# A change to a kernel

A Trainium2 kernel in raw Bass. Each change is traced through the code before it is run; then its result is given, and at the end why.

## The inputs

From the reference program:

~~~python
D_MODEL = 1024
BATCH = 1
SEQ = 1024
DEPTH = 1
DEC_BATCH = 1
DEC_SEQ = 256
PAST_LEN = 128
ATTN_WIDTH = D_MODEL // 2
RWKV_WIDTH = D_MODEL - ATTN_WIDTH
ATTN_HEADS = 4
ATTN_QK_DIM = ATTN_WIDTH // (2 * ATTN_HEADS)
ATTN_V_DIM = 2 * ATTN_QK_DIM
RWKV_HEAD = 64
RWKV_HEADS = RWKV_WIDTH // RWKV_HEAD
DECAY_LORA = 32
AAA_LORA = 32
GATE_LORA = 96
ATTN_COLS = 3 * ATTN_WIDTH
RWKV_COLS = 3 * RWKV_WIDTH + 2 * DECAY_LORA + 2 * AAA_LORA + GATE_LORA
IN_COLS = ATTN_COLS + RWKV_COLS
RWKV_SPLITS = tuple(int(s) for s in np.cumsum([RWKV_WIDTH] * 3 + [DECAY_LORA] * 2 + [AAA_LORA] * 2 + [GATE_LORA])[:-1])
N_EXPERTS = 16
EXPERT_FF = 2 * D_MODEL
CAPACITY_FACTOR = 2
Q_BLOCK = 128
NORM_EPS = 1e-6
GN_EPS = 64e-5
kernel_name = 'hybrid_diffattn_rwkv7_ec_encoder'
_drawn_inputs = setup_inputs
def setup_inputs(seed: int = 0) -> dict:
    key = jax.random.key(seed)
    ks = jax.random.split(key, 32)
    nrm = lambda i, shape, s: jax.random.normal(ks[i], shape, jnp.float32) * s
    L = DEPTH
    return {
        'x_prompt': nrm(0, (BATCH, SEQ, D_MODEL), 1.0),
        'x_sample': nrm(1, (DEC_BATCH, DEC_SEQ, D_MODEL), 1.0),
        'norm1_g': 1.0 + nrm(2, (L, D_MODEL), 0.02),
        'w_in': nrm(3, (L, D_MODEL, IN_COLS), D_MODEL ** -0.5),
        'lambda_qk': nrm(4, (L, 4, ATTN_QK_DIM), 0.1),
        'subln_g': 1.0 + nrm(5, (L, ATTN_V_DIM), 0.02),
        'shift_mu': jax.random.uniform(ks[6], (L, 2, RWKV_COLS), jnp.float32, 0.0, 0.5),
        'w0': jax.random.uniform(ks[7], (L, 2, RWKV_WIDTH), jnp.float32, -6.0, -0.5),
        'w2': nrm(8, (L, 2, DECAY_LORA, RWKV_WIDTH), 0.1 * DECAY_LORA ** -0.5),
        'a0': nrm(9, (L, 2, RWKV_WIDTH), 0.1),
        'a2': nrm(10, (L, 2, AAA_LORA, RWKV_WIDTH), 0.1 * AAA_LORA ** -0.5),
        'g2': nrm(11, (L, GATE_LORA, RWKV_WIDTH), GATE_LORA ** -0.5),
        'k_k': 0.85 + nrm(12, (L, RWKV_WIDTH), 0.02),
        'k_a': 1.0 + nrm(13, (L, RWKV_WIDTH), 0.02),
        'r_k': nrm(14, (L, RWKV_HEADS, RWKV_HEAD), 0.1),
        'lnx_w': 1.0 + nrm(15, (L, RWKV_WIDTH), 0.02),
        'lnx_b': nrm(16, (L, RWKV_WIDTH), 0.02),
        'w_out': nrm(17, (L, D_MODEL, D_MODEL), D_MODEL ** -0.5),
        'norm2_g': 1.0 + nrm(18, (L, D_MODEL), 0.02),
        'w_router': nrm(19, (L, D_MODEL, N_EXPERTS), D_MODEL ** -0.5),
        'w_gate': nrm(20, (L, N_EXPERTS, D_MODEL, EXPERT_FF), D_MODEL ** -0.5),
        'w_up': nrm(21, (L, N_EXPERTS, D_MODEL, EXPERT_FF), D_MODEL ** -0.5),
        'w_down': nrm(22, (L, N_EXPERTS, EXPERT_FF, D_MODEL), EXPERT_FF ** -0.5),
        'final_g': 1.0 + nrm(23, (D_MODEL,), 0.02),
    }
def setup_inputs(seed=0):
    import zlib
    import numpy as np
    out = dict(_drawn_inputs(seed))
    spreads = {}
    factors = {'lambda_qk': 5.417,
     'subln_g': 3.793,
     'w2': 8.0,
     'a0': 3.12,
     'a2': 3.612,
     'k_k': 5.205,
     'k_a': 4.886,
     'lnx_w': 4.621,
     'lnx_b': 7.245,
     'norm2_g': 4.31,
     'final_g': 2.903}
    for name, (base, spread) in spreads.items():
        noise = np.random.default_rng([zlib.crc32(name.encode()), seed]).standard_normal(out[name].shape)
        drawn = base * np.exp(spread * noise) if base else spread * noise
        out[name] = __import__('jax').numpy.asarray(drawn.astype(out[name].dtype))
    for name, factor in factors.items():
        out[name] = (out[name] * factor).astype(out[name].dtype)
    return out
~~~

## The kernel

This version passes the check below. Parts that the changes do not touch are left out, as marked.

~~~python
import math
from contextlib import ExitStack
import concourse.bass as bass
from concourse import mybir
import numpy as np
P = 128
D = 1024
KD = D // P
T0, T1 = 1024, 256
NT = T0 + T1
NTT = NT // P
HEADS_A = 4
AW = 512
RW = 512
RT = RW // P
# ... lines 16 to 19 left out
C = 64
NE = 16
FF = 2048
CAP0, CAP1 = 2 * T0 // NE, 2 * T1 // NE
SLOTS = CAP0 + CAP1
# ... lines 25 to 31 stand in the diff
P_MU = 0
P_W0 = P_MU + 2 * ZT
# ... lines 34 to 40 left out
BIAS_W = T0 + T0 - P
def build(nc, tokens, gains, sub_g, w_in, lam_qk, par, w2, a2, g2, w_out, w_router,
          w_gate, w_up, w_down, c_bias, c_mask, out):
# ... lines 44 to 52 left out
    with ExitStack() as ctx:
        def sb(name, shape, dt=F32):
            return ctx.enter_context(nc.sbuf_tensor(name, shape, dt))
# ... lines 56 to 63 stand in the diff
        small = sb("small", [P, 64])
        subg = sb("subg", [P, P])
        restart = sb("restart", [P, 2 * RT * C])
        g2s = sb("g2s", [GATE, RW])
        lamr = sb("lamr", [P, 384])
        arena = sb("arena", [P, 48140])
        def at(off, *dims):
            n = int(np.prod(dims))
            v = arena[:, off:off + n]
            if len(dims) == 1:
                return v
            if len(dims) == 2:
                return v.rearrange("p (a b) -> p a b", b=dims[1])
            if len(dims) == 3:
                return v.rearrange("p (a b c) -> p a b c", b=dims[1], c=dims[2])
            return v.rearrange("p (a b c d) -> p a b c d", b=dims[1], c=dims[2], d=dims[3])
        F16 = mybir.dt.float16
        W_SCALE = 256.0
        Q_SCALE = 0.125
        PRODUCTS = ((0, 0), (0, 1), (1, 0))
        A_, B_, C_, D_ = 0, 10240, 20480, 25600
        E_ = D_ + ZT * NT
# ... lines 86 to 101 left out
        ps = ctx.enter_context(nc.psum_tensor("ps", [P, 8 * 512], F32))
        carry = sb("carry", [P, 4])
        def bank(b, n=512):
            return ps[:, b * 512:b * 512 + n]
        sems = {}
        def sem(name):
            sems[name] = ctx.enter_context(nc.semaphore(name))
            return sems[name]
        consts_in = sem("consts_in")
        tables_in = sem("tables_in")
# ... lines 112 to 130 left out
        with nc.Block() as block:
            @block.sync
            def _(sp):
                sp.dma_start(ident[:, :], c_mask[:, 0:P]).then_inc(consts_in, 16)
# ... lines 135 to 146 left out
                sp.dma_start(onesbd[:, :], c_mask[:, P:2 * P]).then_inc(tables_in, 16)
# ... lines 148 to 155 stand in the diff
                        sp.wait_ge(w_in_split, 2 * j + b)
# ... lines 157 to 174 left out
            def _(act):
                act.wait_ge(eps_ready, 1)
                def pair(j):
                    for b in range(2):
# ... lines 179 to 181 left out
                        act.activation(small[:, 2 + b:3 + b], small[:, b:b + 1], ACT.Sqrt,
                                       bias=cst[:, 0:1], scale=1.0 / D).then_inc(rms_ready, 1)
# ... lines 184 to 190 left out
                def keep_v(j):
                    for b in range(2):
                        act.wait_ge(v_psum, 2 * j + b + 1)
                        act.activation(vt[:, ds(2 * j + b, 1), :].rearrange("p a b -> p (a b)"),
                                       bank(4 + b), ACT.Copy, scale=1.0 / W_SCALE).then_inc(v_ready, 1)
                def weights_hi(n, b):
                    act.wait_ge(w_in_in[b], 16 * n + 16)
                    act.activation(wb2[:, b, 0], wraw[b], ACT.Copy, scale=W_SCALE).then_inc(w_in_hi, 1)
                pair(0)
                act.wait_ge(wv_in, 16)
                act.activation(wv2[:, 0], wv, ACT.Copy, scale=W_SCALE).then_inc(w_in_hi, 1)
# ... lines 202 to 207 left out
                with act.Fori(0, ZT // 2) as j:
                    for b in range(2):
# ... lines 210 to 214 left out
                        act.activation(zpad[:, b, 2 + T0:2 + NT], ps[:, b * 2048 + T0:b * 2048 + NT],
                                       ACT.Copy, scale=1.0 / W_SCALE).then_inc(proj_out, 1)
                def keep_qk(j, b, more):
# ... lines 218 to 220 left out
                    act.activation(qk[:, 2 * j + b, :], ps[:, b * 2048:b * 2048 + NT], ACT.Copy,
                                   scale=(Q_SCALE if 2 * j + b < HEADS_A else 1.0) / W_SCALE).then_inc(proj_out, 1)
# ... lines 223 to 226 left out
            def _(v):
                v.memset(cst[:, 0:1], NORM_EPS)
                v.memset(carry[:, :], 0.0)
                v.memset(cst[:, 1:2], GN_EPS).then_inc(eps_ready, 1)
# ... lines 231 to 371 left out
        with nc.Block() as block:
# ... lines 373 to 392 left out
            def _(pe):
                pe.wait_ge(tables_in, 5 * 16)
# ... lines 395 to 414 left out
            def _(act):
# ... lines 416 to 419 left out
                for n, (what, f, d, _) in enumerate(items):
# ... lines 421 to 428 left out
                    else:
# ... lines 430 to 434 left out
                        else:
                            first = P_W0 if what == "sig" else P_A0
                            act.activation(oba[:, a % 2], src, ACT.Sigmoid,
                                           bias=pars[:, first + RT * d + f:first + RT * d + f + 1])
# ... lines 439 to 441 left out
            def _(v):
                v.memset(loraw, 0.0).then_inc(loraw_zero, 1)
                v.wait_ge(tables_in, 5 * 16)
# ... lines 445 to 448 left out
                v.tensor_reduce(small[:, 16:18], lamr[:, 256:384].rearrange("p (a b) -> p a b", b=64),
                                AX, ALU.add).then_inc(lam_dot, 1)
# ... lines 451 to 486 left out
        bias = [at(E_ + 2 * KD * P, BIAS_W)] + [at(A_ + 4096 + h * BIAS_W, BIAS_W) for h in range(HEADS_A - 1)]
# ... lines 488 to 496 left out
        NR = 5
# ... lines 498 to 512 left out
        with nc.Block() as block:
# ... lines 514 to 568 left out
            def _(act):
                def probs(u):
                    n = units[u][2]
                    for m in range(2):
                        act.wait_ge(scores_read, 2 * u + m + 1)
                        act.activation(sc[:, u % 2, m, 0:n], sc[:, u % 2, m, 0:n], ACT.Exp,
                                       bias=srow[:, u % NR, m:m + 1],
# ... lines 576 to 598 left out
                act.activation(ostat[:, 1], ostat[:, 0], ACT.Sqrt, bias=cst[:, 0:1],
                               scale=1.0 / P).then_inc(act_small, 1)
                for g, (h, u, w) in enumerate(TAIL):
                    act.wait_ge(oT_psum, g + 1)
                    act.copy(qk[:, h, u * P:(u + w) * P], bank(g % 4, w * P)).then_inc(oT_read, 1)
            @block.vector
            def _(v):
# ... lines 606 to 621 left out
                def difference(u):
# ... lines 623 to 631 left out
                    v.scalar_tensor_tensor(pd[:, u % 2, 0:n], sc[:, u % 2, 1, 0:n], r[:, 5:6],
                                           sc[:, u % 2, 0, 0:n], ALU.mult, ALU.add).then_inc(pd_ready, 1)
# ... lines 634 to 648 left out
                                               ALU.mult, ALU.mult).then_inc(on_ready, 1)
        yacc = at(B_ + RT * NT, RT, NT)
# ... lines 651 to 657 stand in the diff
        ext = [at(o2 + d * 5 * W, 5, W) for d in range(2)]
        o2 += 10 * W
        ar = [[at(o2 + (2 * d + b) * 2 * W, NI, 2, C) for b in range(2)] for d in range(2)]
        o2 += 8 * W
        bt = [at(o2 + d * W, NI, C) for d in range(2)]
        o2 += 2 * W
        kt = [at(o2 + d * W, NI, C) for d in range(2)]
# ... lines 665 to 691 stand in the diff
        assert o1 <= B_
        state = [sb(f"state{d}", [P, RT, C]) for d in range(2)]
        eb = sb("eb", [P, 2, 2, NI])
# ... lines 695 to 698 left out
        cum_ready = [sem(f"cum_ready{d}") for d in range(2)]
# ... lines 700 to 706 stand in the diff
        tok_read = [sem(f"tok_read{d}") for d in range(2)]
        inv_ready = [sem(f"inv_ready{d}") for d in range(2)]
        ax_psum = [sem(f"ax_psum{d}") for d in range(2)]
        prod_ready = [sem(f"prod_ready{d}") for d in range(2)]
        xax_psum = [sem(f"xax_psum{d}") for d in range(2)]
        state_ready = [sem(f"state_ready{d}") for d in range(2)]
        invT_final = [sem(f"invT_final{d}") for d in range(2)]
        g_psum = [sem(f"g_psum{d}") for d in range(2)]
        u_psum = [sem(f"u_psum{d}") for d in range(2)]
# ... lines 716 to 718 left out
        NPR = NL + 4
        TOKENS = {2: ((0, 0), (1, 0)), 3: ((0, 1), (1, 1)), 4: ((0, 2), (1, 2))}
        assert NL == 5
# ... lines 722 to 727 left out
        def place(d, c):
# ... lines 729 to 741 stand in the diff
                for g in range(NG):
# ... lines 743 to 750 left out
                    for d in range(2):
# ... lines 752 to 754 left out
                        sp.dma_start(flat(vb[d]).rearrange("p (a b) -> p a b", b=2 * C),
                                     feat[F_V:F_V + RT, :, first:first + 2 * C].rearrange("t p n -> p t n")
# ... lines 757 to 773 stand in the diff
                def at_bank(d, b, i, w=C):
                    o = (4 * d + b) * 512 + i * w
                    return ps[:, o:o + w]
# ... lines 777 to 782 stand in the diff
                        ins = pe.matmul(out[h], lhsT[h], ident[h, h], start=True, stop=True)
                    return ins
                def step(g):
                    par = g % 2
                    for b, x in ((0, bt), (2, kt)):
                        for d in range(2):
# ... lines 789 to 792 left out
                            for i in range(NI):
                                ins = heads(at_bank(d, b + i // 4, i % 4, 2 * C), x[d][:, i],
# ... lines 795 to 815 stand in the diff
                            x = (vb, bt, kt)[q][dt]
                            for i in range(NI):
                                ins = turned(at_bank(dt, 3, i), x[:, i])
                            ins.then_inc(tok_psum[dt], 1)
# ... lines 820 to 831 stand in the diff
                            pe.wait_ge(state_ready[d], 2 * g + c + 1)
                            if c == 0:
                                pe.wait_ge(tok_read[d], NTOK * (g + 1))
                            for f in range(RT):
                                i = 2 * f + place(d, c)
                                heads(at_bank(d, 3, f), ar[d][par][:, i, 0], state[d][:, f], stop=False)
                                ins = heads(at_bank(d, 3, f), km[d][:, i, 0], tokv[d][:, i], start=False)
                            ins.then_inc(g_psum[d], 1)
                        for d in range(2):
# ... lines 841 to 846 stand in the diff
                        for d in range(2):
                            for f in range(RT):
                                i = 2 * f + place(d, c)
                                heads(at_bank(d, 1, f), state[d][:, f], ar[d][par][:, i, 1], stop=False)
# ... lines 851 to 857 stand in the diff
                for g in range(NG):
                    step(g)
            @block.scalar
            def _(act):
                def decays(g, d):
                    cum, exc = ext[d][:, 0], cin[d][:, 3]
                    act.wait_ge(cum_ready[d], g + 1)
                    for slot, src, sign in (((1, exc, 1), (2, cum, -1)) if d == 0 else ((1, exc, -1), (2, exc, 1))):
                        act.activation(ext[d][:, slot], src, ACT.Exp, scale=sign * DECAY)
                    act.activation(eb[:, g % 2, d, :].unsqueeze(2),
                                   cum.rearrange("p (a b) -> p a b", b=C)[:, :, C - 1:C],
                                   ACT.Exp, scale=DECAY)
                    act.drain()
# ... lines 871 to 883 stand in the diff
                                     bank(4 * dt + 3)).then_inc(tok_read[dt], 1)
                    for c in range(2):
                        for d in range(2):
                            act.wait_ge(g_psum[d], 2 * g + c + 1)
                            act.copy(flat(gu[d]), bank(4 * d + 3, RT * C)).then_inc(prod_ready[d], 1)
                        for d in range(2):
                            act.wait_ge(u_psum[d], 2 * g + c + 1)
                            act.copy(flat(gu[d]), bank(4 * d, RT * C)).then_inc(prod_ready[d], 1)
# ... lines 892 to 900 left out
            def _(v):
# ... lines 902 to 909 left out
                def rates(g, d, part):
# ... lines 911 to 915 left out
                    elif part == 1:
                        v.scalar_tensor_tensor(
                            t2.rearrange("p (a b) -> p a b", b=2 * C), ic_.rearrange("p (a b) -> p a b", b=2 * C), -1.0,
                            pars[:, P_KA:P_KA + RT].unsqueeze(2).broadcast_to([P, RT, 2 * C]), ALU.add, ALU.mult)
                    else:
                        v.scalar_tensor_tensor(t2, t2, 1.0, k_, ALU.add, ALU.mult)
                def blocks(g, d):
                    r_, kk_ = cin[d][:, 0], cin[d][:, 2]
                    ea, er = (ext[d][:, 1 - d], ext[d][:, d])
                    ebk, t1, t2 = (ext[d][:, q] for q in range(2, 5))
                    par = g % 2
                    v.wait_ge(exp_ready[d], g + 1)
                    v.scalar_tensor_tensor(ar[d][par][:, :, 0], items(kk_), -1.0, items(ea), ALU.mult, ALU.mult)
                    v.tensor_tensor(ar[d][par][:, :, 1], items(r_), items(er), ALU.mult)
                    if g:
                        v.wait_ge(tok_psum[d], NTOK * g)
                    v.tensor_tensor(flat(bt[d]), t1, ebk, ALU.mult)
# ... lines 933 to 969 stand in the diff
                        if more:
                            for d in range(2):
                                if c == 0:
                                    running(g + 1, d)
                                else:
                                    blocks(g + 1, d)
                        for d in range(2):
                            v.wait_ge(y_psum[d], 2 * g + c + 1)
                            v.tensor_copy(carry[0:1, 0:1], carry[0:1, 1:2])
                            v.tensor_tensor(flat(state[d][:, :, :]), flat(state[d][:, :, :]),
                                            bank(4 * d + 2, RT * C), ALU.add)
                            first = tokens_of(g, d) + place(d, c) * C
                            y = yacc[:, :, first:first + C]
                            v.tensor_tensor(y, y, bank(4 * d + 1, RT * C).rearrange("p (a b) -> p a b", b=C), ALU.add)
                            v.drain().then_inc(y_read[d], 1)
                            if c == 1 and (not more or STEPS[g + 1][2] == 0):
                                if more:
                                    v.memset(flat(state[d][:, :, :]), 0.0)
                            else:
                                gn, cn = (g, c) if d == 0 else (g + c, 1 - c)
                                e = eb[:, gn % 2, d, :].rearrange("p (a b) -> p a b", b=2)
                                e = e[:, :, place(d, cn):place(d, cn) + 1]
# ... lines 992 to 998 stand in the diff
                    running(0, d)
# ... lines 1000 to 1003 left out
                for d in range(2):
                    v.drain().then_inc(state_ready[d], 1)
                    blocks(0, d)
# ... lines 1007 to 1029 left out
        HALF = T0 // 2
        aff = at(o_aff, HALF)[0:NROW]
        flip = at(o_aff + HALF, P)
# ... lines 1033 to 1049 left out
        with nc.Block() as block:
            @block.sync
            def _(sp):
# ... lines 1053 to 1055 left out
                    sp.dma_start(wo_raw[:, RT * b:RT * b + RT], w_out[RT * b * P:(RT * b + RT) * P]
                                 .rearrange("(k p) n -> p k n", p=P)).then_inc(wo_in[b], 16)
# ... lines 1058 to 1064 stand in the diff
                pool.wait_ge(post_in, 32)
                for f in range(RT - 1):
# ... lines 1067 to 1104 left out
            def _(act):
# ... lines 1106 to 1108 left out
                def root(f):
# ... lines 1110 to 1112 left out
                    act.activation(rstd[:, f % 2].rearrange("p a b -> p (a b)"),
                                   bank(3 + 4 * (f % 2), 2 * NTT), ACT.Sqrt, bias=cst[:, 1:2],
                                   scale=1.0 / C).then_inc(std_ready, 1)
                def weights_hi(first, end):
                    act.wait_ge(wo_in[first // RT], 16)
                    for k in range(first, end):
                        if k >= 2:
                            act.wait_ge(wo_lo, k - 1)
                        act.activation(wo2[:, k, 0], wo_raw[:, k], ACT.Copy, scale=W_SCALE).then_inc(wo_hi, 1)
# ... lines 1122 to 1133 left out
            def _(v):
                def centre(f):
                    v.wait_ge(sum_psum, f + 1)
                    v.scalar_tensor_tensor(yacc[:, f], ps[:, 0:NT], -1.0 / C, yacc[:, f],
                                           ALU.mult, ALU.add).then_inc(centred, 1)
# ... lines 1139 to 1142 left out
                def normed(f):
# ... lines 1144 to 1150 left out
                    v.scalar_tensor_tensor(y, y, pars[:, P_LB + f:P_LB + f + 1], bonus[:, f],
                                           ALU.add, ALU.add).then_inc(normed_ready, 1)
# ... lines 1153 to 1183 left out
        rms6_ready = sem("rms6_ready")
        h6_ready = sem("h6_ready")
# ... lines 1186 to 1193 left out
        def weight_chunk(k, e):
            if k < 16:
                w, rows, cols = (w_gate, w_up)[k // 2 % 2], k % 2 * (D // 2), k // 4 * 512
# ... lines 1197 to 1200 left out
        with nc.Block() as block:
            @block.sync
            def _(sp):
                for k in range(AHEAD):
                    sp.dma_start(slot(k), weight_chunk(k, 0)).then_inc(w_in_ring[k], 16)
                def store(j, b):
# ... lines 1207 to 1209 left out
                    sp.wait_ge(h6_ready, 2 * j + b + 1)
# ... lines 1211 to 1231 left out
            def _(pe):
                pe.drain().then_inc(out_psum, 2)
                pe.wait_ge(tables_in, 8 * 16)
# ... lines 1235 to 1241 left out
                def turn(t, b):
                    pe.wait_ge(h6_ready, t + 1)
# ... lines 1244 to 1276 left out
            def _(act):
                act.drain().then_inc(logit_read, 1)
                def root(t, b):
# ... lines 1280 to 1282 left out
                    act.activation(small[:, 2 + b:3 + b], small[:, b:b + 1], ACT.Sqrt,
                                   bias=cst[:, 0:1], scale=1.0 / D).then_inc(rms6_ready, 1)
                def keep(t, b):
# ... lines 1286 to 1289 left out
                    act.copy(logit[:, ds(t, 1)].rearrange("p a b -> p (a b)"),
                             bank(6, NE)).then_inc(logit_read, 1)
# ... lines 1292 to 1306 left out
            def _(v):
# ... lines 1308 to 1314 left out
                v.wait_ge(tables_in, 8 * 16)
                with v.Fori(0, NTT // 2) as j:
                    for b in range(2):
                        v.wait_ge(out_psum, 2 * j + b + 3)
                        v.wait_ge(x6_in[b], 16 * j + 16)
                        v.scalar_tensor_tensor(x6[:, b], ps[:, b * 1024:(b + 1) * 1024], 1.0 / W_SCALE,
                                               x6[:, b], ALU.mult, ALU.add).then_inc(x2_ready, 1)
                        v.wait_ge(rms6_ready, 2 * j + b + 1)
# ... lines 1323 to 1325 left out
                        v.scalar_tensor_tensor(h6[:, b], x6[:, b], small[:, 4 + b:5 + b], g2n,
                                               ALU.mult, ALU.mult).then_inc(h6_ready, 1)
# ... lines 1328 to 1391 left out
        with nc.Block() as block:
# ... lines 1393 to 1406 left out
            def _(pool):
# ... lines 1408 to 1416 left out
                def add_rows(e):
# ... lines 1418 to 1420 left out
                    for g, (src, n) in enumerate(((ye, CAP0), (ys, CAP1))):
                        pool.indirect_dma_start(resid[:, :],
                                                bass.IndirectOffsetOnAxis(ap=icol[0:n, 1, g:g + 1], axis=0),
                                                src[0:n], None, compute_op=ALU.add).then_inc(added, 16)
# ... lines 1425 to 1435 left out
            def _(pe):
# ... lines 1437 to 1442 left out
                pe.matmul(bank(1, 2 * NE), flip, picked[:, :, 32:32 + NE], start=True, stop=True).then_inc(vi_psum, 1)
# ... lines 1444 to 1503 left out
            def _(act):
                def hi(k, e, pieces):
                    for q in pieces:
                        if q == 0:
                            act.wait_ge(w_in_ring[k % RING], 16 * (NK // RING) * e + 16 * (k // RING + 1))
                        act.activation(split[k % SPLIT][:, q * PW:(q + 1) * PW], ring[k % RING][:, q * PW:(q + 1) * PW],
                                       ACT.Copy, scale=W_SCALE).then_inc(w_hi, 1)
# ... lines 1511 to 1522 left out
                def expert(e, last):
                    for n in range(NFT):
                        act.wait_ge(gu_psum, NFT * e + (n + 1))
                        act.wait_ge(hid_ready, NFT * e + (n + 1))
                        act.activation(sil[:, n % 2], ps[:, (n % 2) * 512:(n % 2) * 512 + SLOTS],
                                       ACT.Silu, scale=1.0 / W_SCALE).then_inc(silu_ready, 1)
# ... lines 1529 to 1541 left out
                    act.activation(ys[0:CAP1], ys[0:CAP1], ACT.Copy, scale=gate_e[0:CAP1, 1:2]).then_inc(y_gated, 1)
# ... lines 1543 to 1552 left out
            def _(v):
# ... lines 1554 to 1627 left out
                v.tensor_tensor(isel[:, 0, 0:NE], which[:, 1], ps[:, 512 + NE:512 + 2 * NE], ALU.add)
# ... lines 1629 to 1642 left out
        gf = at(D_ + 4 * D, D)
        jf = at(D_ + 5 * D, D)
# ... lines 1645 to 1652 stand in the diff
            def _(sp):
                for b in range(NTT // 2):
                    sp.dma_start(xf[:, 2 * b:2 * b + 2], resid[2 * b * P:(2 * b + 2) * P, :]
                                 .rearrange("(t p) n -> p t n", p=P)).then_inc(XF[b][0], 16)
# ... lines 1657 to 1663 stand in the diff
            def _(act):
                for t in range(NTT):
                    act.wait_ge(XF[t // 2][0], XF[t // 2][1] + 16)
# ... lines 1667 to 1682 stand in the diff
    cols = [row == col, block]
    row, col = row % C, np.arange(C)[None, :]
# ... lines 1685 to 1695 stand in the diff
    import concourse.bacc as bacc
    from concourse.bass_utils import run_bass_kernel_spmd
    x = {k: np.asarray(v) for k, v in inputs.items()}
    def tiles(a, n):
        a = a.reshape(-1, a.shape[-1])
        full = np.zeros((a.shape[0], n * P), np.float32)
        full[:, :a.shape[1]] = a
        return full.reshape(-1, P).T
    par = np.concatenate([tiles(x["shift_mu"][0], ZT)] + [tiles(x[k][0], RT) for k in ("w0", "a0")]
                         + [tiles(x[k][0].reshape(1, RW), RT) for k in ("k_k", "k_a", "r_k", "lnx_w", "lnx_b")], axis=1)
    dist = np.abs(np.arange(P)[:, None] - (np.arange(BIAS_W)[None, :] - (T0 - P))).astype(np.float32)
    arrays = {
        "tokens": np.concatenate([x["x_prompt"][0], x["x_sample"][0]], axis=0),
        "gains": np.stack([x["norm1_g"][0], x["norm2_g"][0], x["final_g"]]),
# ... lines 1710 to 1728 left out
~~~

## The check

Each version is built for the chip and then run in the instruction-level simulator with its race detector on. The run must end, and the outputs must be finite and agree with the reference within bounds. A version can fail by a data race, a semaphore race, a deadlock, NaN or inf, wrong values, a read of memory that it has not written, or a refusal by the build. The simulator fills memory that was never written with NaN and refuses most reads of bytes that still belong to an earlier tile.

## Change 1, to the kernel above

~~~diff
--- before.py
+++ after.py
@@ -25,7 +25,9 @@
 LAMBDA_INIT = 0.8 - 0.6 * math.exp(-0.3 * 0)
 NORM_EPS, GN_EPS = 1e-6, 64e-5
 DECAY = -math.exp(-0.5)
-LEVELS = (1, 2, 4, 8, 16, 32)
+LEVELS = (1, 2, 4, 8, 16)
+HB = C // 2
+N_LVL = 2 * len(LEVELS) + 1
 CHUNKS = ((0, 512), (512, 512), (1024, 256))
 F_R, F_K, F_V, F_KK, F_SIG, F_IC, F_BONUS, F_GATE = 0, 4, 8, 12, 16, 24, 32, 36
 N_FEAT = 40
@@ -56,8 +58,7 @@
         ident = sb("ident", [P, P])
         onesbd = sb("onesbd", [P, P])
         causal = sb("causal", [P, 2, 2 * C])
-        lvl = sb("lvl", [P, 2, len(LEVELS), C])
-        ident2 = sb("ident2", [P, C])
+        lvl = sb("lvl", [P, N_LVL, HB])
         pars = sb("pars", [P, N_PAR])
         muc = sb("muc", [P, ZT])
         cst = sb("cst", [P, 4])
@@ -148,8 +149,8 @@
                 sp.dma_start(subg[:, :], sub_g.partition_broadcast(P)).then_inc(tables_in, 16)
                 sp.dma_start(causal[:, :, :].rearrange("p a b -> p (a b)"),
                              c_mask[:, 2 * P:2 * P + 4 * C]).then_inc(tables_in, 16)
-                sp.dma_start(lvl[:, :, :, :].rearrange("p a b c -> p (a b c)"),
-                             c_mask[:, 2 * P + 4 * C:2 * P + (4 + 2 * len(LEVELS)) * C]).then_inc(tables_in, 16)
+                sp.dma_start(lvl[:, :, :].rearrange("p a b -> p (a b)"),
+                             c_mask[:, 2 * P + 4 * C:2 * P + 4 * C + N_LVL * HB]).then_inc(tables_in, 16)
                 sp.dma_start(lamr[:, 0:256], lam_qk.partition_broadcast(P)).then_inc(tables_in, 16)
                 with sp.Fori(1, (ZT - 2) // 2) as j:
                     for b in range(2):
@@ -651,7 +652,8 @@
         R1, R2 = A_, C_
         NI = 2 * RT
         W = NI * C
-        NL = len(LEVELS) - 1
+        WH = NI * HB
+        NL = len(LEVELS)
         o2 = R2
         cin = [at(o2 + d * 5 * W, 5, W) for d in range(2)]
         o2 += 10 * W
@@ -665,27 +667,31 @@
         o2 += 2 * W
         vb = [at(o2 + d * W, NI, C) for d in range(2)]
         o2 += 2 * W
-        bm = [at(o2 + d * 2 * W, NI, 2, C) for d in range(2)]
-        o2 += 4 * W
+        bm = [at(o2 + d * W, NI, C) for d in range(2)]
+        o2 += 2 * W
         km = [at(o2 + d * 2 * W, NI, 2, C) for d in range(2)]
         o2 += 4 * W
-        inv = [at(o2 + d * W, NI, C) for d in range(2)]
-        o2 += 2 * W
         invT = [at(o2 + d * W, NI, C) for d in range(2)]
         o2 += 2 * W
-        prod_a = at(o2, 2 * (NL - 1), NI, C)
-        o2 += 2 * (NL - 1) * W
+        pair_diag = [at(o2 + d * WH, NI, HB) for d in range(2)]
+        o2 += 2 * WH
+        pair_off = [at(o2 + d * WH, NI, HB) for d in range(2)]
+        o2 += 2 * WH
+        inv = [at(o2 + d * WH, NI, HB) for d in range(2)]
+        o2 += 2 * WH
+        invT_diag = [at(o2 + d * WH, NI, HB) for d in range(2)]
+        o2 += 2 * WH
+        prods = at(o2, 2 * NL, NI, HB)
+        o2 += 2 * NL * WH
         assert o2 <= E_ + 2 * KD * P + 2 * (NT + 3)
         o1 = R1
-        alv = [at(o1 + d * NL * W, NL, NI, C) for d in range(2)]
-        o1 += 2 * NL * W
+        alv = [at(o1 + d * (NL - 1) * WH, NL - 1, NI, HB) for d in range(2)]
+        o1 += 2 * (NL - 1) * WH
         tokb = [at(o1 + d * W, NI, C) for d in range(2)]
         o1 += 2 * W
         tokk = [at(o1 + d * W, NI, C) for d in range(2)]
         o1 += 2 * W
         tokv = [at(o1 + d * W, NI, C) for d in range(2)]
-        o1 += 2 * W
-        prod_b = at(o1, 2, NI, C)
         o1 += 2 * W
         gu = [at(o1 + d * RT * C, RT, C) for d in range(2)]
         o1 += 2 * RT * C
@@ -700,7 +706,9 @@
         exp_ready = [sem(f"exp_ready{d}") for d in range(2)]
         bd_ready = [sem(f"bd_ready{d}") for d in range(2)]
         pairs_psum = [sem(f"pairs_psum{d}") for d in range(2)]
+        diag_read = [sem(f"diag_read{d}") for d in range(2)]
         masks_ready = [sem(f"masks_ready{d}") for d in range(2)]
+        diag_kept = [sem(f"diag_kept{d}") for d in range(2)]
         first_psum = [sem(f"first_psum{d}") for d in range(2)]
         lvl_masked = [sem(f"lvl_masked{d}") for d in range(2)]
         tok_psum = [sem(f"tok_psum{d}") for d in range(2)]
@@ -729,13 +737,23 @@
             return c if d == 0 else 1 - c
         def flat(x):
             return x.rearrange("p a b -> p (a b)")
+        Q = [slice(HB * q, HB * q + HB) for q in range(4)]
+        def early(d, h):
+            return 2 * h + d
+        def late(d, h):
+            return 2 * h + 1 - d
         def prod(d, l):
-            return prod_a[:, 2 * (l - 1) + d] if l < NL else prod_b[:, d]
+            return prods[:, 2 * (l - 1) + d]
         def half_of(x, l, second):
             m = LEVELS[l]
             return x.rearrange("p (a w b) -> p a w b", w=2, b=m)[:, :, int(second)]
         def packed(x, l):
             return x.rearrange("p (a b) -> p a b", b=LEVELS[l])
+        def pair_banks(d, b):
+            return ps[:, (4 * d + b) * 512:(4 * d + b + 2) * 512]
+        def pair_block(d, q, s):
+            x = pair_banks(d, 0)[Q[q]].rearrange("p (a w b) -> p a w b", w=2, b=C)
+            return x[:, :, 0, s * HB:(s + 1) * HB]
         with nc.Block() as block:
             @block.sync
             def _(sp):
@@ -757,17 +775,29 @@
                                      ).then_inc(vb_in[d], 16)
             @block.gpsimd
             def _(pool):
-                pool.memset(prod_a.rearrange("p l a b -> p (l a b)"), 0.0)
-                pool.memset(prod_b.rearrange("p l a b -> p (l a b)"), 0.0)
+                pool.memset(prods.rearrange("p l a b -> p (l a b)"), 0.0)
+                for d in range(2):
+                    pool.memset(flat(invT[d]), 0.0)
                 pool.memset(yacc.rearrange("p a b -> p (a b)"), 0.0).then_inc(zeroed, 1)
+                def masked(g, d, levels):
+                    pool.wait_ge(diag_read[d], g + 1)
+                    for l in levels:
+                        pool.tensor_tensor(alv[d][:, l - 1], pair_diag[d],
+                                           lvl[:, NL * d + l:NL * d + l + 1, :].broadcast_to([P, NI, HB]),
+                                           ALU.mult).then_inc(lvl_masked[d], 1)
+                def keep_diag(g, d):
+                    pool.wait_ge(inv_ready[d], NL * g + NL)
+                    if g:
+                        pool.wait_ge(u_psum[d], 2 * g)
+                    for q in range(4):
+                        ins = pool.tensor_copy(invT[d][Q[q], :, q % 2 * HB:(q % 2 + 1) * HB], invT_diag[d][Q[q]])
+                    ins.then_inc(diag_kept[d], 1)
                 for g in range(NG):
-                    for levels in ((1,), range(2, NL + 1)):
+                    for levels in ((1,), range(2, NL)):
                         for d in range(2):
-                            pool.wait_ge(masks_ready[d], 3 * g + 2)
-                            for l in levels:
-                                pool.tensor_tensor(alv[d][:, l - 1], bm[d][:, :, 0],
-                                                   lvl[:, d, l:l + 1, :].broadcast_to([P, NI, C]),
-                                                   ALU.mult).then_inc(lvl_masked[d], 1)
+                            masked(g, d, levels)
+                    for d in range(2):
+                        keep_diag(g, d)
             @block.tensor
             def _(pe):
                 H = (slice(0, C), slice(C, 2 * C))
@@ -777,6 +807,14 @@
                 def heads(out, lhsT, rhs, start=True, stop=True):
                     for h in H:
                         ins = pe.matmul(out[h], lhsT[h], rhs[h], start=start, stop=stop)
+                    return ins
+                def blocks(out, lhsT, rhs):
+                    for q in Q:
+                        ins = pe.matmul(out[q], lhsT[q], rhs[q], start=True, stop=True)
+                    return ins
+                def blocks_turned(out, lhsT):
+                    for q in Q:
+                        ins = pe.matmul(out[q], lhsT[q], ident[q, q], start=True, stop=True)
                     return ins
                 def turned(out, lhsT):
                     for h in H:
@@ -795,21 +833,28 @@
                                             ar[d][par][:, i].rearrange("p a b -> p (a b)"))
                             ins.then_inc(pairs_psum[d], 1)
                     for d in range(2):
-                        pe.wait_ge(masks_ready[d], 3 * g + 2)
+                        pe.wait_ge(masks_ready[d], 2 * g + 1)
                         for i in range(NI):
-                            ins = turned(at_bank(d, 0, i), invT[d][:, i])
+                            ins = blocks_turned(at_bank(d, 0, i, HB), invT_diag[d][:, i])
                         ins.then_inc(first_psum[d], 1)
                     for l in range(1, NL + 1):
                         for d in range(2):
                             pe.wait_ge(inv_ready[d], NL * g + l)
-                            pe.wait_ge(lvl_masked[d], NL * g + l)
+                            if l < NL:
+                                pe.wait_ge(lvl_masked[d], (NL - 1) * g + l)
                             for i in range(NI):
-                                ins = heads(packed(at_bank(d, 0, i, C // 2), l), alv[d][:, l - 1, i],
-                                            half_of(inv[d][:, i], l, d == 1))
+                                if l < NL:
+                                    ins = blocks(packed(at_bank(d, 0, i, HB // 2), l), alv[d][:, l - 1, i],
+                                                 half_of(inv[d][:, i], l, d == 1))
+                                else:
+                                    for h in range(2):
+                                        e, t = Q[early(d, h)], Q[late(d, h)]
+                                        ins = pe.matmul(at_bank(d, 0, i, HB)[t], pair_off[d][e, i], inv[d][e, i],
+                                                        start=True, stop=True)
                             ins.then_inc(ax_psum[d], 1)
                         for dt, q in TOKENS.get(l, ()):
                             if q == 0:
-                                pe.wait_ge(masks_ready[dt], 3 * g + 3)
+                                pe.wait_ge(masks_ready[dt], 2 * g + 2)
                                 pe.wait_ge(vb_in[dt], 16 * g + 16)
                             else:
                                 pe.wait_ge(tok_read[dt], NTOK * g + q)
@@ -820,12 +865,19 @@
                         for d in range(2):
                             pe.wait_ge(prod_ready[d], NPR * g + l)
                             if l == 1:
-                                pe.wait_ge(masks_ready[d], 3 * g + 3)
+                                pe.wait_ge(masks_ready[d], 2 * g + 2)
                             for i in range(NI):
                                 x = prod(d, l)[:, i]
                                 if l < NL:
-                                    heads(packed(at_bank(d, 1, i, C // 2), l), invT[d][:, i], half_of(x, l, d == 1))
-                                ins = heads(packed(at_bank(d, 2, i, C // 2), l), x, half_of(invT[d][:, i], l, d == 0))
+                                    blocks(packed(at_bank(d, 1, i, HB // 2), l), invT_diag[d][:, i],
+                                           half_of(x, l, d == 1))
+                                    ins = blocks(packed(at_bank(d, 2, i, HB // 2), l), x,
+                                                 half_of(invT_diag[d][:, i], l, d == 0))
+                                else:
+                                    for h in range(2):
+                                        e, t = Q[early(d, h)], Q[late(d, h)]
+                                        ins = pe.matmul(at_bank(d, 2, i, HB)[e], x[t], invT_diag[d][t, i],
+                                                        start=True, stop=True)
                             ins.then_inc(xax_psum[d], 1)
                     for c in range(2):
                         for d in range(2):
@@ -841,6 +893,7 @@
                             pe.wait_ge(prod_ready[d], NPR * g + NL + 2 * c + 1)
                             if c == 0:
                                 pe.wait_ge(invT_final[d], g + 1)
+                                pe.wait_ge(diag_kept[d], g + 1)
                             for f in range(RT):
                                 ins = heads(at_bank(d, 0, f), invT[d][:, 2 * f + place(d, c)], gu[d][:, f])
                             ins.then_inc(u_psum[d], 1)
@@ -851,7 +904,7 @@
                                 heads(at_bank(d, 1, f), tokv[d][:, i], km[d][:, i, 1], start=False, stop=False)
                                 if f == 0:
                                     pe.wait_ge(prod_ready[d], NPR * g + NL + 2 * c + 2)
-                                heads(at_bank(d, 1, f), gu[d][:, f], bm[d][:, i, 1], start=False)
+                                heads(at_bank(d, 1, f), gu[d][:, f], bm[d][:, i], start=False)
                                 heads(at_bank(d, 2, f), tokb[d][:, i], gu[d][:, f], stop=False)
                                 ins = heads(at_bank(d, 2, f), tokk[d][:, i], tokv[d][:, i], start=False)
                             ins.then_inc(y_psum[d], 1)
@@ -871,13 +924,22 @@
                     act.activation(cum, cum, ACT.Exp, scale=(DECAY if d == 0 else -DECAY)).then_inc(exp_ready[d], 1)
                 def step(g):
                     for d in range(2):
+                        act.wait_ge(pairs_psum[d], 2 * g + 1)
+                        for q in range(4):
+                            ins = act.copy(pair_diag[d][Q[q]], pair_block(d, q, q % 2))
+                        ins.then_inc(diag_read[d], 1)
+                    for d in range(2):
                         act.wait_ge(first_psum[d], g + 1)
-                        act.copy(flat(inv[d]), bank(4 * d)).then_inc(inv_ready[d], 1)
+                        act.copy(flat(inv[d]), bank(4 * d, WH)).then_inc(inv_ready[d], 1)
                     for l in range(1, NL + 1):
                         for d in range(2):
                             act.wait_ge(ax_psum[d], NL * g + l)
-                            act.copy(half_of(flat(prod(d, l)), l, d == 1),
-                                     packed(bank(4 * d, W // 2), l)).then_inc(prod_ready[d], 1)
+                            if l < NL:
+                                ins = act.copy(half_of(flat(prod(d, l)), l, d == 1),
+                                               packed(bank(4 * d, WH // 2), l))
+                            else:
+                                ins = act.copy(flat(prod(d, l)), bank(4 * d, WH))
+                            ins.then_inc(prod_ready[d], 1)
                         for dt, q in TOKENS.get(l, ()):
                             act.wait_ge(tok_psum[dt], NTOK * g + q + 1)
                             act.copy(flat((tokv, tokb, tokk)[q][dt]),
@@ -933,37 +995,47 @@
                     v.tensor_tensor(flat(kt[d]), t2, ebk, ALU.mult)
                     v.drain().then_inc(bd_ready[d], 1)
                     v.drain().then_inc(cin_free[d], 1)
-                def pair_banks(d, b):
-                    return ps[:, (4 * d + b) * 512:(4 * d + b + 2) * 512]
-                def mask_pairs(d, m, b):
-                    v.tensor_tensor(m[d].rearrange("p a b c -> p a (b c)"),
-                                    pair_banks(d, b).rearrange("p (a b) -> p a b", b=2 * C),
+                def start_inverse(g, d):
+                    v.wait_ge(diag_read[d], g + 1)
+                    v.tensor_tensor(inv[d], pair_diag[d],
+                                    lvl[:, NL * d:NL * d + 1, :].broadcast_to([P, NI, HB]), ALU.mult)
+                    v.drain()
+                    v.tensor_tensor(invT_diag[d], inv[d],
+                                    lvl[:, 2 * NL:2 * NL + 1, :].broadcast_to([P, NI, HB]), ALU.add)
+                def read_pairs(g, d):
+                    v.tensor_tensor(bm[d], pair_banks(d, 0).rearrange("p (a w b) -> p a w b", w=2, b=C)[:, :, 1],
+                                    causal[:, d:d + 1, C:2 * C].broadcast_to([P, NI, C]), ALU.mult)
+                    for h in range(2):
+                        v.tensor_copy(pair_off[d][Q[early(d, h)]], pair_block(d, early(d, h), 1 - d))
+                    v.drain().then_inc(masks_ready[d], 1)
+                def mask_kt(g, d):
+                    v.wait_ge(pairs_psum[d], 2 * g + 2)
+                    v.tensor_tensor(km[d].rearrange("p a b c -> p a (b c)"),
+                                    pair_banks(d, 2).rearrange("p (a b) -> p a b", b=2 * C),
                                     causal[:, d:d + 1, :].broadcast_to([P, NI, 2 * C]), ALU.mult)
                     v.drain().then_inc(masks_ready[d], 1)
                 def step(g):
                     more = g + 1 < NG
                     for d in range(2):
-                        v.wait_ge(pairs_psum[d], 2 * g + 1)
-                        v.tensor_tensor(inv[d], pair_banks(d, 0).rearrange("p (a w b) -> p a w b", w=2, b=C)[:, :, 0],
-                                        lvl[:, d, 0:1, :].broadcast_to([P, NI, C]), ALU.mult)
-                        v.drain()
-                        v.tensor_tensor(invT[d], inv[d], ident2[:, :].unsqueeze(1).broadcast_to([P, NI, C]),
-                                        ALU.add)
-                        v.drain().then_inc(masks_ready[d], 1)
+                        start_inverse(g, d)
+                        read_pairs(g, d)
                     for d in range(2):
-                        mask_pairs(d, bm, 0)
-                    for d in range(2):
-                        v.wait_ge(pairs_psum[d], 2 * g + 2)
-                        mask_pairs(d, km, 2)
+                        mask_kt(g, d)
                     for l in range(1, NL + 1):
                         for d in range(2):
                             v.wait_ge(xax_psum[d], NL * g + l)
                             if l < NL:
                                 x = half_of(flat(inv[d]), l, d == 1)
-                                v.tensor_tensor(x, x, packed(bank(4 * d + 1, W // 2), l), ALU.add)
-                            x = half_of(flat(invT[d]), l, d == 0)
-                            v.tensor_tensor(x, x, packed(bank(4 * d + 2, W // 2), l), ALU.add)
-                            v.drain().then_inc(inv_ready[d] if l < NL else invT_final[d], 1)
+                                v.tensor_tensor(x, x, packed(bank(4 * d + 1, WH // 2), l), ALU.add)
+                                x = half_of(flat(invT_diag[d]), l, d == 0)
+                                v.tensor_tensor(x, x, packed(bank(4 * d + 2, WH // 2), l), ALU.add)
+                                v.drain().then_inc(inv_ready[d], 1)
+                            else:
+                                for h in range(2):
+                                    e = Q[early(d, h)]
+                                    v.tensor_copy(invT[d][e, :, (1 - d) * HB:(2 - d) * HB],
+                                                  bank(4 * d + 2, WH)[e].rearrange("p (a b) -> p a b", b=HB))
+                                v.drain().then_inc(invT_final[d], 1)
                             if more and 2 <= l <= 4:
                                 rates(g + 1, d, l - 2)
                     for c in range(2):
@@ -992,7 +1064,6 @@
                                 v.tensor_tensor(state[d][:, :, :], state[d][:, :, :],
                                                 e.broadcast_to([P, RT, C]), ALU.mult)
                             v.drain().then_inc(state_ready[d], 1)
-                v.tensor_tensor(ident2[:, :], ident[:, 0:C], ident[:, C:2 * C], ALU.add)
                 for d in range(2):
                     v.memset(flat(state[d][:, :, :]), 0.0)
                 for d in range(2):
@@ -1058,7 +1129,7 @@
                 for b in range(2):
                     sp.dma_start(x6[:, b], tokens[b * P:(b + 1) * P, :]).then_inc(x6_in[b], 16)
                 sp.dma_start(g2n, gains[1:2, :].partition_broadcast(P)).then_inc(tables_in, 16)
-                sp.dma_start(flip, c_mask[:, 2 * P + (4 + 2 * len(LEVELS)) * C:]).then_inc(tables_in, 16)
+                sp.dma_start(flip, c_mask[:, 2 * P + 4 * C + N_LVL * HB:]).then_inc(tables_in, 16)
                 sp.dma_start(wr, w_router.rearrange("(k p) n -> p k n", p=P)).then_inc(tables_in, 16)
             @block.gpsimd
             def _(pool):
@@ -1645,8 +1716,6 @@
         xf_in = sem("xf_in")
         XF = [(x_in[0], 16 * (NTT // 2)), (x_in[1], 16 * (NTT // 2)), (x6_in[0], 16 * (NTT // 2)),
               (x6_in[1], 16 * (NTT // 2)), (xf_in, 0)]
-        rmsf = sem("rmsf")
-        yf_ready = sem("yf_ready")
         out_stored = sem("out_stored")
         with nc.Block() as block:
             @block.sync
@@ -1657,7 +1726,7 @@
                     if b == 0:
                         sp.dma_start(gf, gains[2:3, :].partition_broadcast(P)).then_inc(tables_in, 16)
                 for t in range(NTT):
-                    sp.wait_ge(yf_ready, t + 1)
+                    sp.wait_ge(h6_ready, NTT + t + 1)
                     sp.dma_start(out[t * P:(t + 1) * P, :], xf[:, t]).then_inc(out_stored, 16)
                 sp.wait_ge(out_stored, 16 * NTT)
             @block.scalar
@@ -1667,16 +1736,16 @@
                     act.activation(jf, xf[:, t], ACT.Square, accum_out=small[:, t:t + 1])
                     act.drain()
                     act.activation(small[:, 16 + t:17 + t], small[:, t:t + 1], ACT.Sqrt,
-                                   bias=cst[:, 0:1], scale=1.0 / D).then_inc(rmsf, 1)
+                                   bias=cst[:, 0:1], scale=1.0 / D).then_inc(rms6_ready, 1)
             @block.vector
             def _(v):
                 v.wait_ge(tables_in, 9 * 16)
                 for t in range(NTT):
-                    v.wait_ge(rmsf, t + 1)
+                    v.wait_ge(rms6_ready, NTT + t + 1)
                     v.reciprocal(small[:, 32 + t:33 + t], small[:, 16 + t:17 + t])
                     v.drain()
                     v.scalar_tensor_tensor(xf[:, t], xf[:, t], small[:, 32 + t:33 + t], gf,
-                                           ALU.mult, ALU.mult).then_inc(yf_ready, 1)
+                                           ALU.mult, ALU.mult).then_inc(h6_ready, 1)
 def masks():
     row, col = np.arange(P)[:, None], np.arange(P)[None, :]
     block = row // C == col // C
@@ -1685,11 +1754,13 @@
     for d in range(2):
         before = row < col if d == 0 else row > col
         cols += [before, before | (row == col)]
+    row, col = np.arange(P)[:, None] % HB, np.arange(HB)[None, :]
     for d in range(2):
         for m in LEVELS:
             same = row // (2 * m) == col // (2 * m)
             first, second = (row, col) if d == 0 else (col, row)
             cols.append(same & (first % (2 * m) < m) & (second % (2 * m) >= m))
+    cols.append(row == col)
     cols.append(np.eye(P)[::-1])
     return np.concatenate([c.astype(np.float32) for c in cols], axis=1)
 def kernel(**inputs):
~~~

### Trace

1. The diff, in order.
   - Constants: LEVELS loses 32; HB = 32 and N_LVL = 11 are new.
   - `lvl` becomes [P, 11, 32], with its DMA resized, and `ident2` goes.
   - Arena: `bm` is halved; `pair_diag`, `pair_off`, `inv`, `invT_diag` and `prods` are 32 wide; `alv` has four levels; `prod_b` goes.
   - Semaphores: `diag_read` and `diag_kept` come in per direction; `rmsf` and `yf_ready` go.
   - Pool: memsets `prods` and `invT`, masks `alv` from `pair_diag`, copies diagonals in `keep_diag`.
   - PE: 32-row tiles in banks 4d to 4d+2, and a separate last level.
   - ACT: copies PSUM diagonal blocks to `pair_diag`.
   - Vector: `start_inverse`, `read_pairs`, `mask_kt` and a new last level.
   - Final block: reuses `rms6_ready` and `h6_ready` offset by NTT.
   - `masks()` and the `flip` offset change.

2. Do the mask columns line up? `masks()` emits 128 + 128 + 4·64 = 512 columns, then 10 level masks of 32, one `row == col` of 32, and flip. `lvl` reads 11·32 = 352 from 512, and flip starts at 864. Index `NL * d + l` covers 0..9 and `2 * NL` = 10 is the identity. `row` is taken modulo HB, so every quadrant gets the same pattern. These agree.

3. Do the arena sizes hold? W = 512 and WH = 256. In R2, `bm`+`inv`+`prod_a` took 2048+1024+4096 = 7168. Now `bm`, four pairs of WH and `prods` take 1024+2048+2560 = 5632. R1 shrinks as well, so both asserts keep holding. `prods` index `2*(l-1)+d` reaches 9 of 10; `alv` index `l-1` reaches 3 of 4.

4. Is the new last level the right product? For d=0, M is upper triangular per 64 block, with diagonal blocks A, B and off block −O. The wanted corner of `invT` is A⁻¹·O·B⁻¹. The first matmul writes [t] = `pair_off[e]`ᵀ·`inv[e]` = Oᵀ·A⁻ᵀ. The second writes [e] = x[t]ᵀ·`invT_diag[t]` = A⁻¹·O·B⁻¹. Vector stores it at columns `(1 - d) * HB`, 32..63. For d=1, early is 2h+1, late is 2h, the block read is s = 0 and the columns are 0..31. `inv` is complete by then, because levels 1..4 all satisfy `l < NL`. The off block needs no mask: every row precedes every column. `bm` takes w = 1 with `causal` columns C..2C, as the former second half did.

5. Does the last level read unwritten bytes? PE writes only quadrants t of bank 4d, while ACT copies `bank(4 * d, WH)` on all partitions. The transposes into `at_bank(d, 0, i, HB)` filled all 256 columns in every quadrant earlier, so the other quadrants are finite leftovers, and only `x[t]` is used. For l < 5 ACT fills half of each `prods` slice and the pool memset supplies the other half.

6. Do the counters agree? `masks_ready` now rises by `read_pairs` and `mask_kt`, two per step: PE waits 2g+1 and 2g+2, and the d loops run in that order. `lvl_masked` rises by four (1, then 2..4); PE waits 4g+l for l < 5, so at g=1 it waits 5..8. `inv_ready` rises once by ACT and four times by vector: 5g+1..5g+5. `prod_ready` keeps five level increments plus four, matching NPR = 9.

7. Can `keep_diag` block? It waits `inv_ready` 5g+5, which needs all four mask levels, issued earlier on the same queue. For g > 0 it also waits `u_psum` 2g, already due from the previous step. PE waits `diag_kept` g+1 only at u, after level 5. No cycle appears, at g=0 or later.

8. Is `invT` raced? Pool writes Q[q] at columns `q % 2 * HB`; vector writes the opposite column half of e. The bytes are disjoint. Pool's write over u's old reads is held by `pool.wait_ge(u_psum[d], 2 * g)`. Vector's is held by `xax_psum`, later on PE than u of step g-1; the Trainium skill's tensor engine page states that MATMULs complete in program order. The initial memset precedes vector's write through `lvl_masked`.

9. Does one increment on the last of four pool copies cover the first three? Quadrants 0..3 belong to different Q7 cores. The Trainium skill's GPSIMD page warns that consecutive Pool instructions are no barrier between cores, but also says completion needs all eight cores, idle ones included, and each core takes its share in sequence. So core 0 must be past q=0 before q=3 completes. No pool instruction reads another core's fresh output. For ACT's four copies, `eps_ready` is a like case in the passing kernel: one increment on the third memset covers the first, which ACT reads.

10. Are reused buffers safe across steps? ACT overwrites `pair_diag` at g+1 after `pairs_psum` 2g+3, which PE issues after waiting for `lvl_masked` 4g+4 and `masks_ready`, so both readers are done. Vector overwrites `invT_diag` only after that `diag_read`, and PE had waited `diag_kept` g+1. `alv`, `bm` and `pair_off` follow by the same chain.

11. Are there bank conflicts? ACT reads banks 4d, 4d+1 while PE fills 4d+2, 4d+3 with kt pairs. Vector reads 4d, 4d+1 only after `diag_read[d]`; ACT is then at most on the other direction. PE's transposes wait for `masks_ready` 2g+1, after vector's drain. Row tile q writes quadrant q; at level 5 row tile e writes quadrant t, after ACT and vector drained the previous level (`inv_ready` 5g+5). Two row tiles never share a bank and quadrant at once. In level 5's second product, bank 4d+2 was read by vector before that same count.

12. Are the operands legal? Matmuls start at partitions 0, 32, 64 and 96 with 32 rows; the Trainium skill names these four as tile positions. Whether the builder adds a limit at 96 is not printed. Pool touches SBUF only. Vector's `start_inverse` has both inputs at partition 0, with a drain before `inv` is read back.

13. Do the reused final semaphores start at NTT = 10? Vector increments `h6_ready` once per tile, and its waits on `rms6_ready` reach 10; the loop around `root` is left out. The new waits are 11..20. Four semaphores enter and two leave, net two; the total is in omitted lines.

14. Forecast: no printed line yields a fault. The riskiest access is pool's write of `invT` diagonals beside vector's corner write and PE's read. It is closed by disjoint columns, `u_psum` 2g, and PE's wait on `diag_kept` g+1. Residual doubt sits with partition-96 matmuls and the semaphore total. A pass is expected.

Verdict before the run: it passes the check (chance of passing: 80 in 100).

### Result

The version passed the check. It also gave the right result on a Trainium2 chip.

## Why change 1 passed

A near version failed with a data race:

~~~text
PsumBankConflict: PSUM bank conflict (core 0): Activation READ(ps) and the earlier DVE READ(ps) both use PSUM bank 0, partitions 0-31, and nothing orders them: the earlier instruction is DVE instruction #735 and engine Activation is only synchronized with DVE instructions through #729.
Prior Instruction I-18885 : DVE TensorCopy out=[dt.float32@arena_set+42496:[[48140, 32], [1, 256]]] in=[dt.float32@ps_set+32:[[4096, 32], [128, 8], [1, 32]]] 
Current Instruction I-18116 : ACT TensorCopy wait:S[pairs_psum0]>=1 out=[dt.float32@arena_set+41984:[[48140, 32], [1, 256]]] in=[dt.float32@ps_set:[[4096, 32], [128, 8], [1, 32]]] 
~~~

From that version to this one:

~~~diff
--- before.py
+++ after.py
@@ -1003,11 +1003,10 @@
                     v.tensor_tensor(invT_diag[d], inv[d],
                                     lvl[:, 2 * NL:2 * NL + 1, :].broadcast_to([P, NI, HB]), ALU.add)
-                    v.drain().then_inc(masks_ready[d], 1)
                 def read_pairs(g, d):
-                    v.wait_ge(pairs_psum[d], 2 * g + 1)
                     v.tensor_tensor(bm[d], pair_banks(d, 0).rearrange("p (a w b) -> p a w b", w=2, b=C)[:, :, 1],
                                     causal[:, d:d + 1, C:2 * C].broadcast_to([P, NI, C]), ALU.mult)
                     for h in range(2):
                         v.tensor_copy(pair_off[d][Q[early(d, h)]], pair_block(d, early(d, h), 1 - d))
+                    v.drain().then_inc(masks_ready[d], 1)
                 def mask_kt(g, d):
                     v.wait_ge(pairs_psum[d], 2 * g + 2)
@@ -1019,6 +1018,6 @@
                     more = g + 1 < NG
                     for d in range(2):
+                        start_inverse(g, d)
                         read_pairs(g, d)
-                        start_inverse(g, d)
                     for d in range(2):
                         mask_kt(g, d)
~~~

The version holds because the Vector engine touches the pair banks only after ACT has finished with them. `start_inverse` runs first and opens with `v.wait_ge(diag_read[d], g + 1)`. `diag_read` rises on the last of ACT's four copies from `pair_block(d, q, q % 2)`. The PSUM reads in `read_pairs` follow on the same queue. ACT's next access to bank 4d waits for `first_psum`. PE issues those transposes only after `masks_ready` 2g+1, which now sits on the drain after those reads.

The near version ran `read_pairs` first, gated only by `pairs_psum`, the same semaphore that releases ACT's copies. Its message shows the clash: DVE reading `ps_set+32`, the `pair_off` copy for d=0, and ACT reading `ps_set`, the `pair_diag` copy, both in bank 0, partitions 0-31. The columns differ and both accesses are reads. The deciding rule is on the Trainium skill's PSUM page and matches the message: two engines may not access one bank and 32-partition quadrant at once, read against read included. That page reports the error and wrong data on trn2 for such pairs. The near version on a chip: not run.

The trace in hindsight. Step 11 decided it: "Vector reads 4d, 4d+1 only after `diag_read[d]`" is the ordering that the near version lacks.

Step 9 is false in "Quadrants 0..3 belong to different Q7 cores". Cores are counted from the operand's start partition, so each 32-partition copy runs on cores 0 and 1. Its conclusion stands, since the same cores take the four copies in order. Those cores also write partitions that other cores cleared in the `invT` memset. The `lvl_masked` chain into `inv_ready` closes that, because the masking covers all 128 partitions.

The result settles the two doubts left open: the matmuls at partition 96 in step 12, and the semaphore total in step 13, which rested on left-out lines.

To carry over. When a change makes a second engine read a PSUM bank that another engine already reads, check that one waits for the other's completion. A shared wait on the producer orders neither, and read against read in one bank and quadrant still collides.
